# A change to a kernel

A Trainium2 kernel in raw Bass. Each change is traced through the code before it is run; then its result is given, and at the end why.

## The inputs

From the reference program:

~~~python
D_MODEL = 1024
BATCH = 1
SEQ = 1024
DEPTH = 1
HEAD_DIM = 64
N_ATT_HEADS = 6
N_KV_GROUPS = 2
ATT_WIDTH = N_ATT_HEADS * HEAD_DIM
KV_WIDTH = N_KV_GROUPS * HEAD_DIM
N_IDX_HEADS = 8
IDX_DIM = 32
TOPK_MAX = 256
Q_BLOCK = 128
CONV_CHANNELS = 384
SHORT_CONV_K = 3
N_CROSS_HEADS = 4
CROSS_WIDTH = N_CROSS_HEADS * HEAD_DIM
MEM_LEN = 256
N_BRANCHES = 3
D_FF = 2816
FFN_CONV_K = 3
ROPE_THETA = 500000.0
ROPE_FRACTION = 4
NORM_EPS = 1e-6
PROJ_SIZES = (ATT_WIDTH, KV_WIDTH, KV_WIDTH, N_IDX_HEADS * IDX_DIM, IDX_DIM, N_IDX_HEADS,
              3 * CONV_CHANNELS, CROSS_WIDTH, N_BRANCHES * D_MODEL)
PROJ_WIDTH = sum(PROJ_SIZES)
N_MIXERS = 2
N_MEM = 256
MEM_HEADS = 4
MEM_HD = 64
SB_HEADS = 12
SB_HD = 64
SB_BLOCK = 128
HG_HEADS = 6
HG_DK = 128
HG_DV = 128
HG_CHUNK = 64
D_FF_2 = 4 * D_MODEL
D_MIX = SB_HEADS * SB_HD + MEM_HEADS * MEM_HD
SB_PROJ = 3 * SB_HEADS * SB_HD + MEM_HEADS * MEM_HD
N_LAYERS_A = (DEPTH + N_MIXERS - 1) // N_MIXERS
LN_EPS = 1e-5
def setup_inputs(seed=0):
    out = dict(first_inputs(seed))
    for name, value in second_inputs(seed + 1).items():
        if name != "x":
            out[name + "_2"] = value
    return out
def setup_inputs(seed=0):
    import zlib
    import numpy as np
    out = dict(_drawn_inputs(seed))
    spreads = {}
    factors = {'b_gate': 8.0, 'g_mem': 8.0, 'g_ffn': 4.074, 'g_final': 2.702, 'ln_ffn_b_2': 2.782}
    for name, (base, spread) in spreads.items():
        noise = np.random.default_rng([zlib.crc32(name.encode()), seed]).standard_normal(out[name].shape)
        drawn = base * np.exp(spread * noise) if base else spread * noise
        out[name] = __import__('jax').numpy.asarray(drawn.astype(out[name].dtype))
    for name, factor in factors.items():
        out[name] = (out[name] * factor).astype(out[name].dtype)
    return out
~~~

## The kernel

This version passes the check below. Parts that the changes do not touch are left out, as marked.

~~~python
from contextlib import ExitStack
import numpy as np
import concourse.bass as bass
from concourse import mybir
F32 = mybir.dt.float32
F32R = mybir.dt.float32r
ACT = mybir.ActivationFunctionType
ALU = mybir.AluOpType
AX = mybir.AxisListType
P = 128
S = 1024
D = 1024
KB = D // P
TB = S // P
MEM = 256
HD = 64
ATT_H, GROUPS = 6, 2
IDX_H, IDX_D = 8, 32
TOPK = 256
# ... lines 20 to 26 left out
SCALE = HD ** -0.5
IDX_SCALE = (IDX_H * IDX_D) ** -0.5
NEG = -1e30
TAKEN = -3e38
# ... lines 31 to 37 left out
T_MEM = 8
T_CONV = 14
T_GATE = 23
# ... lines 41 to 78 left out
def logits_at(s, j):
    first, last = DSA_X0[s - 2] - 1, DSA_X0[s - 1] - 2
# ... lines 81 to 90 left out
    step, half, rows = (HD, HD // 8, P) if t >= T_K else (IDX_D, IDX_D // 8, IDX_D if t == T_KI else P)
# ... lines 92 to 120 left out
def cols(h):
    return slice(0, S) if h is None else slice(512 * h, 512 * h + 512)
def place(norm, k, h):
    ps = pieces(norm)
    return ps.index((k, h)) if (k, h) in ps else ps.index((k, None))
def squares_before(norm, k=0, h=None):
    return sum(len(pieces(n)) for n in range(1, norm)) + (place(norm, k, h) if k else 0)
def added_before(norm, k=0, h=None):
    return (sum(1 <= p[0] < KB - 1 for n in range(1, norm) for p in pieces(n))
            + (sum(1 <= p[0] < KB - 1 for p in pieces(norm)[:place(norm, k, h)]) if k else 0))
def summed_before(norm, k=0, h=None):
# ... lines 132 to 137 stand in the diff
    body(0)
    with eng.Fori(1, n) as i:
        body(i)
def build(nc, io, out):
    with ExitStack() as ctx:
        base = (nc.sbuf_base + 31) // 32 * 32
        def at(name, shape, dtype, kib):
            return nc.alloc_sbuf_tensor_at(name, shape, dtype, offset=base + int(kib * 1024))
        def sem(name):
            return ctx.enter_context(nc.semaphore(name))
# ... lines 148 to 152 left out
        a_hi = at("a_hi", [P, KB, S], F32R, 24)
        a_lo = at("a_lo", [P, KB, S], F32R, 56)
        T = at("T", [P, 4, S], F32, 88)
        mats = {name: at(name, [P, P], F32, kib) for name, kib in MATRICES.items()}
        ident, ones = mats["ident"], mats["ones"]
# ... lines 158 to 161 left out
        Y0 = 112
        k_f = at("k_f", [P, S], F32, Y0)
        q_f = at("q_f", [P, 3, S], F32, Y0 + 4)
        v_f = at("v_f", [P, TB, P], F32, Y0 + 16)
        score = at("score", [P, score_at(TB)], F32, Y0 + 20)
        rope_tab = at("rope_tab", [P, 4, S], F32, Y0 + 20)
        x_in = at("x_in", [P, KB, S], F32, Y0 + 38)
        qi_f = at("qi_f", [P, 2, S], F32, Y0 + 38)
        ki_f = at("ki_f", [P, S], F32, Y0 + 46)
        qc_f = at("qc_f", [P, 2, S], F32, Y0 + 98)
        x_squares = at("x_squares", [P, KB, 512], F32, Y0 + 74)
# ... lines 173 to 184 stand in the diff
        yc_hi = at("yc_hi", [P, 3, S], F32R, Y0 + 74)
        yc_lo = at("yc_lo", [P, 3, S], F32R, Y0 + 86)
        gates = at("gates", [P, 4, S], F32, Y0 + 38)
        ya_f = at("ya_f", [P, 3, S], F32, Y0 + 38)
        ya_hi = at("ya_hi", [P, 3, S], F32R, Y0 + 58)
        ya_lo = at("ya_lo", [P, 3, S], F32R, Y0 + 70)
        back = at("back", [P, 4, S], F32, Y0 + 82)
        kk_hi = [at(f"kk_hi{g}", [P, S], F32R, Y0 + (98, 102)[g]) for g in range(GROUPS)]
        kk_lo = [at(f"kk_lo{g}", [P, S], F32R, Y0 + (106, 54)[g]) for g in range(GROUPS)]
# ... lines 194 to 210 left out
        def par(name, k=0):
            return small[:, SMALL[name] + k:SMALL[name] + k + 1]
        own_sum, own_total, own_square = tiny[:, 232:240], tiny[:, 240:248], tiny[:, 248:256]
        row_max, neg_max = tiny[:, 0:8], tiny[:, 8:16]
        row_least = neg_max
        row_sum, inv_sum = tiny[:, 16:24], tiny[:, 24:32]
        std, rstd = tiny[:, 32:40], tiny[:, 40:48]
        best = tiny[:, 48:96].rearrange("p (b e) -> p b e", e=8)
        taps_act, taps_dve = tiny[:, 96:96 + 6 * FG], tiny[:, 128:128 + 6 * FG]
        wi_f = tiny[:, 160:160 + TB * IDX_H].rearrange("p (i h) -> p i h", h=IDX_H)
        dense = ctx.enter_context(nc.psum_tensor("dense", [P, 2, S], F32))
        side = ctx.enter_context(nc.psum_tensor("side", [P, 2, S], F32))
        weights_loaded = [sem(f"weights_loaded{r}") for r in range(RAW)]
        weights_rounded, weights_split = sem("weights_rounded"), sem("weights_split")
        tile_done, first_done = sem("tile_done"), sem("first_of_two_done")
        sums_free = pair("sums_free")
# ... lines 227 to 239 left out
        parts = {n: (sem(n + "_rounded"), sem(n + "_split")) for n in (
            "h", "mem", "ym", "yc", "ya", "merged", "h2", "hidden", "x2", "mem2", "y2", "x3", "hidden2")}
        yc_ready = sem("conv_out_ready")
# ... lines 243 to 248 left out
        mturned = sem("mem_values_turned")
        lg_ready, lg_max, lg_exp, lg_p = sem("logits_ready"), sem("row_max_ready"), sem("exp_ready"), sem("probs_ready")
        lg_t, lg_tc, lg_o, lg_oc = (sem("probs_turned"), sem("probs_copied"), sem("heads_ready"), sem("heads_copied"))
# ... lines 252 to 257 left out
        conv_used = sem("conv_gate_used")
# ... lines 259 to 301 left out
        def emptied(eng, u, i=0, per=0):
            eng.wait_ge(sums_free[u % 2], i * (per // 2) + (u // 2 + 1))
# ... lines 304 to 312 left out
        def meet(eng, me, count):
            count[0] += 1
            eng.drain().then_inc(met[me], 1)
            for other in met:
                if other != me:
                    eng.wait_ge(met[other], count[0])
# ... lines 319 to 414 left out
        def _(pe):
            met_n = [0]
            def halves(psum, s, width=S):
                return [psum[:, s, c:min(c + 512, width)] for c in range(0, width, 512)]
            def product(slot, outs, hi, lo, blocks, at_block=0, ready=None, begin=0, end=True, order=range(KB)):
                for b in range(begin, blocks):
                    k = order[b]
                    w = slice(P * (at_block + k), P * (at_block + k) + P)
                    stop = end and b == blocks - 1
                    if ready is not None:
                        pe.wait_ge(ready, b + 1)
                    for c, o in enumerate(outs):
                        x = slice(c * 512, c * 512 + o.shape[-1])
                        pe.matmul(o, w_hi[:, slot, w], hi[:, k, x], start=b == 0, stop=False)
                        pe.matmul(o, w_hi[:, slot, w], lo[:, k, x], start=False, stop=False)
                    for c, o in enumerate(outs):
                        x = slice(c * 512, c * 512 + o.shape[-1])
                        last = pe.matmul(o, w_lo[:, slot, w], hi[:, k, x], start=False, stop=stop)
                return last
            def tile(t, u, hi=a_hi, lo=a_lo, blocks=KB, width=S, at_block=0, ready=None, i=0, per=(0, 0),
                     done=tile_done):
                s = u % 2
                if u >= 2:
                    pe.wait_ge(sums_free[s], i * (per[1] // 2) + u // 2)
                pe.wait_ge(weights_split, i * per[0] + (t + 1))
                product(t % 2, halves(dense, s, width), hi, lo, blocks, at_block, ready).then_inc(done, 1)
# ... lines 441 to 463 left out
            def first_two(t, u, ready, sums=None, spread=None, sums_at=2, spread_at=6, lag=4):
                for n in range(KB + lag):
# ... lines 466 to 469 left out
                    for m in range(2):
# ... lines 471 to 473 left out
                        if b == 0:
                            if u + m >= 2:
                                pe.wait_ge(sums_free[(u + m) % 2], (u + m) // 2)
                            pe.wait_ge(weights_split, t + m + 1)
# ... lines 478 to 480 left out
                for m in range(2):
# ... lines 482 to 485 left out
                    last.then_inc(tile_done, 1)
# ... lines 487 to 509 left out
            def last_two(norm, t, u, sums):
                for m in range(2):
                    pe.wait_ge(sums_free[(u + m) % 2], (u + m) // 2)
                    pe.wait_ge(weights_split, t + m + 1)
                    half_product(t + m, half_bank(norm, KB - 2 + m, 0), a_hi, a_lo, 0, 0, KB, KB).then_inc(half_tile, 1)
# ... lines 515 to 517 left out
                half_product(t, o, a_hi, a_lo, 1, 3, KB, KB).then_inc(tile_done, 1)
                spread(norm, 0)
                half_product(t + 1, half_bank(norm, KB - 1, 1), a_hi, a_lo, 1, 0, KB, KB).then_inc(tile_done, 1)
# ... lines 521 to 525 left out
            def memory_spread():
                pe.wait_ge(mem_diag, 1)
                pe.matmul(side[:, 1, 0:MEM], ones[:, :], T[:, 2, 0:MEM], start=True, stop=True).then_inc(mem_spread, 1)
# ... lines 529 to 531 left out
            for t in range(T_KI, T_MEM):
# ... lines 533 to 537 left out
                if t == 2:
                    pe.wait_ge(sums_free[0], 1)
                    pe.wait_ge(weights_split, t + 1)
                    product(0, halves(dense, 0), a_hi, a_lo, KB // 2, end=False)
                    memory_spread()
                    product(0, halves(dense, 0), a_hi, a_lo, KB, begin=KB // 2).then_inc(tile_done, 1)
                    pe.wait_ge(mem_scaled, KB)
                    emptied(pe, T_KI)
                    for b in range(TB):
                        last = pe.matmul(side[:, 0, b * IDX_H:b * IDX_H + IDX_H], T[:, 0, b * P:b * P + P],
                                         small[:, SMALL["pick_wi"]:SMALL["pick_wi"] + IDX_H], start=True, stop=True,
                                         skip_group_check=True)
                    last.then_inc(wi_turned, 1)
            def memory_block(t, b):
                if b == 0:
                    pe.wait_ge(sums_free[t % 2], t // 2)
                    pe.wait_ge(weights_split, t + 1)
# ... lines 555 to 557 left out
                if b == KB - 1:
                    last.then_inc(tile_done, 1)
# ... lines 560 to 563 left out
            for b in range(TB):
                last = pe.transpose(side[:, 1, b * P:b * P + P], T[:, T_V % 2, b * P:b * P + P], ident[:, :])
            last.then_inc(att_v_turned, 1)
            pe.wait_ge(idx_split, 1 + IDX_H)
            for n in range(IDX_STEPS):
                i, h = TOPK // P + n // IDX_H, n % IDX_H
                q = slice(i * P - TOPK, i * P - TOPK + P)
                if n >= 2:
                    pe.wait_ge(rel_ready, n - 1)
                if n == 1:
                    pe.wait_ge(att_v_taken, 1)
                for c in range(0, P * (i + 1), 512):
                    e = min(P * (i + 1), c + 512)
                    last = pe.matmul(side[:, n % 2, c:e], qi_stack[0:STACK, h, q], ki_stack[0:STACK, c:e], start=True, stop=True)
                last.then_inc(idx_ready, 1)
                m = n + BEFORE_INDEX
                if m < IDX_STEPS:
                    memory_block(T_MEM + m // KB, m % KB)
            pe.wait_ge(rel_ready, IDX_STEPS)
            def probs_turn(n, n0, blocks):
                pe.wait_ge(lg_p, n0 + n + 1)
                if n >= 2:
                    pe.wait_ge(lg_oc, n0 + n - 1)
                for b in range(blocks):
                    last = pe.transpose(dense[:, n % 2, b * P:b * P + P], T[:, n % 2, b * P:b * P + P], ident[:, :])
                last.then_inc(lg_t, 1)
            def memory(u_kv, qc, n0):
                emptied(pe, u_kv + 2)
                emptied(pe, u_kv + 3)
                for mt in range(2):
                    for j in range(2):
                        last = pe.transpose(side[:, 0, mt * MEM + j * P:mt * MEM + j * P + P],
                                            vm_t[:, j, mt * P:mt * P + P], ident[:, :])
                last.then_inc(mturned, 1)
                meet(pe, "pe", met_n)
                for n in range(TB + 2):
                    if n < TB:
                        if n >= 2:
                            pe.wait_ge(lg_exp, n0 + n - 1)
                        for h in range(4):
                            o = 512 * (h % 2) + MEM * (h // 2)
                            r = slice(HD * (h % 2), HD * (h % 2) + HD)
                            last = pe.matmul(side[:, n % 2, o:o + MEM], qc[r, h // 2, n * P:n * P + P], km_f[r, h // 2, :],
                                             start=h < 2, stop=True, skip_group_check=True)
                        last.then_inc(lg_ready, 1)
                    if 1 <= n <= TB:
                        probs_turn(n - 1, n0, KB)
                    if n >= 2:
                        b = n - 2
                        pe.wait_ge(lg_tc, n0 + b + 1)
                        for h in range(4):
                            q = 2 * (h % 2) + h // 2
                            for mt in range(2):
                                last = pe.matmul(dense[:, b % 2, h * P:h * P + P], vm_f[:, mt, h // 2 * P:h // 2 * P + P],
                                                 T[:, 2 + b % 2, (2 * q + mt) * P:(2 * q + mt) * P + P],
# ... lines 619 to 627 stand in the diff
                        t = T_GATE + 4 * j + c
                        if c < 3:
                            tile(t, t, i=i, per=(8, 8))
# ... lines 631 to 637 stand in the diff
                            product(t % 2, halves(side, j), ym_hi, ym_lo, 2, at_block=3).then_inc(tile_done, 1)
            repeat(pe, 4, gate_blocks)
            pe.wait_ge(k_low, GROUPS)
            for s in range(2):
                pe.wait_ge(branch_free[s], 4)
                emptied(pe, T_ATT - 2 + s)
            def att_logits(n):
                s, j = n // REP, n % REP
                i, g = DSA_PLAN[s]
                pe.wait_ge(q_low, s + 1)
                if n >= 2:
                    pe.wait_ge(d_least, n - 1)
                for c in range(0, P * (i + 1), 512):
                    e = min(P * (i + 1), c + 512)
                    pe.matmul(side[:, n % 2, c:e], qq[:, s % DSA_QUERIES, j, :], kk_hi[g][:, c:e], start=True, stop=False)
                    last = pe.matmul(side[:, n % 2, c:e], qq[:, s % DSA_QUERIES, j, :], kk_lo[g][:, c:e], start=False, stop=True)
# ... lines 654 to 680 left out
            pe.wait_ge(weights_split, T_ATT + 1)
            pe.wait_ge(parts["ya"][1], TB // 2)
            half_product(T_ATT, dense[:, T_ATT % 2, cols(0)], ya_hi, ya_lo, 0, 0, 3, 3)
            pe.wait_ge(d_taken, DSA_STEPS)
            pe.wait_ge(parts["ya"][1], TB)
            half_product(T_ATT, dense[:, T_ATT % 2, cols(1)], ya_hi, ya_lo, 1, 0, 3, 3).then_inc(first_done, 1)
            for n in range(KB // 2):
# ... lines 688 to 692 left out
                product(t % 2, halves(side, n % 2), ya_hi, ya_lo, 3, at_block=3).then_inc(tile_done, 1)
# ... lines 694 to 699 left out
            def feed(t0, u0, ups, hidden, blocks, per, begin, n0, halve=False):
                def group(i):
# ... lines 702 to 708 left out
                    pe.wait_ge(weights_split, i * per[0] + (t + 1))
                    for m in range(2):
                        u = u0 + ups + m
                        pe.wait_ge(sums_free[u % 2], i * (per[1] // 2) + u // 2)
                        if m == 0:
                            pe.wait_ge(hidden, i * blocks + (n0 + blocks - 1))
                        product(t % 2, halves(dense, u % 2), b_hi, b_lo, blocks - 1, m * blocks, end=False)
                    pe.wait_ge(hidden, i * blocks + (n0 + blocks))
                    for m in range(2):
                        product(t % 2, halves(dense, (u0 + ups + m) % 2), b_hi, b_lo, blocks, m * blocks, begin=blocks - 1
                                ).then_inc(tile_done if m else first_done, 1)
# ... lines 720 to 740 left out
            def project(p, c, half, begin, end):
                t = T_SB + 3 * p + c
                if begin == 0:
                    if half == 0:
                        pe.wait_ge(weights_split, t + 1)
# ... lines 746 to 789 left out
            def values(u):
                head, kind, b = u // HEAD_STEPS, u % HEAD_STEPS // 4, 3 - u % 4
                c0, kb = P * b if kind < 2 else 0, b + 4 * (kind == 1)
                first = u % 4 == 0 and kind < 2
# ... lines 794 to 800 left out
                pe.matmul(o, sv[:, head % 3, kb, :], wt_lo[:, u % 2, c0:512], start=False, stop=group_end(u) is not None,
                          skip_group_check=True).then_inc(pv_done, 1)
# ... lines 803 to 857 left out
        def _(act):
            met_n = [0]
# ... lines 860 to 874 left out
            def high(norm, k, h, src, which):
                act.wait_ge(scaled, KB * (2 * norm + h) + k + 1)
                act.activation(a_hi[:, k, cols(h)], src[:, cols(h)], ACT.Copy).then_inc(parts[which][0], 1)
            def shift(norm, k, h, bias, which):
                act.wait_ge(scaled, KB * (2 * norm + h) + k + 1)
                act.activation(x_res[:, k, cols(h)], third(k)[:, cols(h)], ACT.Identity, bias=par(bias, k)).then_inc(shifted, 1)
                act.drain()
                if which is None:
                    act.dma_start(out[:, k, cols(h)], x_res[:, k, cols(h)]).then_inc(out_stored, 16)
                else:
                    act.activation(a_hi[:, k, cols(h)], x_res[:, k, cols(h)], ACT.Copy).then_inc(parts[which][0], 1)
# ... lines 886 to 907 left out
            def swap_rows(t):
                act.drain()
# ... lines 910 to 922 left out
            for t in range(T_KI, T_MEM):
                act.wait_ge(tile_done, t + 1)
                if t >= 2:
                    act.wait_ge(roped, t - 1)
                act.activation(T[:, t % 2, :], dense[:, t % 2, :], ACT.Copy).then_inc(sums_free[t % 2], 1)
                if t < T_V and t != 1:
                    swap_rows(t)
                if t == 1:
                    act.wait_ge(mem_own, 1)
                    act.activation(std[:, 0:2], own_sum[:, 0:2], ACT.Sqrt, bias=EPS_RMS, scale=1.0 / D).then_inc(mem_std, 1)
                    for k in range(KB):
                        act.wait_ge(mem_scaled, k + 1)
                        act.activation(m_hi[:, k, :], m_in[:, k, :], ACT.Copy).then_inc(parts["mem"][0], 1)
# ... lines 936 to 938 left out
            def memory_copy(t, u, n, qc):
                act.wait_ge(tile_done, t + 1)
                dst, width = (km_f[:, n, :], MEM) if n < 2 else (vm_t[:, n - 2, :], MEM) if n < 4 else (qc[:, n - 4, :], S)
                act.activation(dst, dense[:, u % 2, 0:width], ACT.Copy).then_inc(sums_free[u % 2], 1)
            for n in range(IDX_STEPS):
# ... lines 944 to 951 left out
                act.activation(T[:, n % 2, 0:P * (i + 1)], side[:, n % 2, 0:P * (i + 1)], ACT.Relu).then_inc(rel_ready, 1)
# ... lines 953 to 955 left out
            def memory(yf, y0, n0):
                meet(act, "act", met_n)
                for n in range(TB + 2):
                    if n < TB:
                        act.wait_ge(lg_max, n0 + n + 1)
                        if n >= 2:
                            act.wait_ge(lg_t, n0 + n - 1)
                        for q in range(4):
                            e = 4 * (n % 2) + q
                            last = act.activation(T[:, n % 2, q * MEM:q * MEM + MEM], side[:, n % 2, q * MEM:q * MEM + MEM],
                                                  ACT.Exp, bias=neg_max[:, e:e + 1], scale=SCALE,
                                                  accum_out=row_sum[:, e:e + 1])
                        last.then_inc(lg_exp, 1)
                    if 1 <= n <= TB:
                        copy_turned(n - 1, n0, S)
                    if n >= 2:
                        b = n - 2
                        act.wait_ge(lg_o, n0 + b + 1)
                        heads = dense[:, b % 2, 0:512].rearrange("p (j e q) -> p j e q", j=2, e=2)
                        for e in range(2):
                            r = slice(HD * e, HD * e + HD)
                            last = act.activation(yf[r, y0:y0 + 2, b * P:b * P + P], heads[r, :, e, :], ACT.Copy)
                        last.then_inc(lg_oc, 1)
            def copy_turned(n, n0, width):
                act.wait_ge(lg_t, n0 + n + 1)
# ... lines 981 to 991 stand in the diff
                    act.wait_ge(d_ready, REP * (s - DSA_QUERIES + 1))
                act.activation(qq[group_rows(g), s % DSA_QUERIES, :, :], q_f[group_rows(g), :, i * P:i * P + P], ACT.Copy,
                               scale=-SCALE).then_inc(q_high, 1)
            for g in range(GROUPS):
# ... lines 996 to 1009 stand in the diff
            def gate_blocks(i):
                first = isinstance(i, int)
                for j in range(2):
                    t = T_GATE + 4 * j
                    for c in range(3):
                        b = SMALL["b_gate"] + 3 * j + c
                        act.activation(bias_now[:, :], small[:, b:b + 1] if first else small[:, bass.ds(i * 6 + b, 1)], ACT.Copy)
                        act.drain()
                        act.wait_ge(tile_done, i * 8 + (t + c + 1))
                        dst = T[:, j, :] if c == 0 else gates[:, 2 * j + c - 1, :]
                        if not first and c == 0:
                            act.wait_ge(gate_spilled[j], i * 16)
                        if not first and c == 1:
                            act.wait_ge(part_spilled[j], i * 16)
                        act.activation(dst, dense[:, (t + c) % 2, :], ACT.Sigmoid, bias=bias_now[:, :]
                                       ).then_inc(sums_free[(t + c) % 2], 1)
                        act.drain()
                        if c == 0:
                            act.dma_start(spill_gate[bass.ds(i * 2 + j, 1)].rearrange("a p s -> p (a s)")
                                          if not first else spill_gate[j], T[:, j, :]).then_inc(gate_spilled[j], 16)
                    act.wait_ge(part_ready, i * 2 + (j + 1))
                    act.dma_start(spill_part[bass.ds(i * 2 + j, 1)].rearrange("a p s -> p (a s)")
                                  if not first else spill_part[j], gates[:, 2 * j, :]).then_inc(part_spilled[j], 16)
# ... lines 1033 to 1037 left out
            def exponentials(n):
                e = n % 8
                act.wait_ge(d_least, n + 1)
                act.activation(strip_of(n), strip_of(n), ACT.Exp, bias=row_least[:, e:e + 1], scale=-1.0,
                               accum_out=row_sum[:, e:e + 1]).then_inc(d_exp, 1)
# ... lines 1043 to 1047 left out
            for x in range(len(DSA_TURNS) + DSA_LAG + 1):
                if x < len(DSA_TURNS):
# ... lines 1050 to 1052 left out
                    act.activation(pt[:, x % 4, :], att_turn_bank(x), ACT.Copy).then_inc(d_copied, 1)
# ... lines 1054 to 1072 left out
            for j in range(KB):
# ... lines 1074 to 1076 left out
                act.activation(a_hi[:, j, :], T[:, j % 2, :], ACT.Copy).then_inc(parts["merged"][0], 1)
# ... lines 1078 to 1081 left out
            act.activation(m_hi[:, :, :], m_in[:, :, :], ACT.Copy).then_inc(parts["mem2"][0], 1)
# ... lines 1083 to 1099 left out
            def gated(i, t0, n_f, f0, per):
                cols = SMALL["taps_ff"] + 6 * f0
                act.drain()
                act.activation(taps_act[:, 0:6 * n_f], small[:, bass.ds(i * (6 * FG) + cols, 6 * n_f)]
                               if not isinstance(i, int) else small[:, cols:cols + 6 * n_f], ACT.Copy)
                act.drain()
                for f in range(n_f):
                    for c in range(2):
                        t = t0 + 2 * f + c
                        u = gu[0] + 2 * f + c
                        act.wait_ge(tile_done, i * per + (t + 1))
# ... lines 1111 to 1113 left out
                        act.activation(T[:, slot, :], dense[:, u % 2, :], ACT.Copy,
                                       scale=taps_act[:, 6 * f + 3 * c + 2:6 * f + 3 * c + 3]).then_inc(tap_ready, 1)
# ... lines 1116 to 1155 left out
            def take_q(p, half):
# ... lines 1157 to 1161 left out
                for e in range(2):
                    if 2 * p + e >= 3:
                        act.wait_ge(z_ready, HEAD_STEPS * (2 * p + e - 2))
                    for d in range(2):
                        last = act.activation(qs_hi[HD * d:HD * d + HD, (2 * p + e) % 3, x], src[HD * e:HD * e + HD, :], ACT.Copy,
                                              scale=SCALE)
# ... lines 1168 to 1275 left out
        def _(dve):
            met_n = [0]
# ... lines 1278 to 1337 left out
            def low(dst, k, src, which, n):
                dve.wait_ge(parts[which][0], n)
                dve.tensor_tensor(dst[1], src, dst[0].bitcast(F32), ALU.subtract).then_inc(parts[which][1], 1)
# ... lines 1341 to 1368 left out
            dve.drain()
# ... lines 1370 to 1380 left out
            def rotate(t, dst, rows=P):
# ... lines 1382 to 1385 left out
                dve.drain()
                return dve.tensor_tensor(dst, dst, T[r, other, :], ALU.add)
            def stack_low(t):
                if t == T_KI:
                    dve.wait_ge(idx_round, 1)
                    dve.tensor_tensor(ki_stack[2 * IDX_D:STACK, :], ki_f[0:IDX_D, :], ki_stack[0:IDX_D, :].bitcast(F32),
                                      ALU.subtract).then_inc(idx_split, 1)
                    return
                for h in range(4):
                    n = 4 * (t - T_QI) + h
                    dve.wait_ge(idx_round, n + 2)
                    dve.tensor_tensor(qi_stack[IDX_D:2 * IDX_D, n, :], qi_f[IDX_D * h:IDX_D * h + IDX_D, t - T_QI, TOPK:S],
                                      qi_stack[0:IDX_D, n, :].bitcast(F32), ALU.subtract).then_inc(idx_split, 1)
# ... lines 1399 to 1401 left out
            dve.drain().then_inc(roped, 1)
# ... lines 1403 to 1408 left out
            dve.tensor_copy(v_f[:, :, :], side[:, 1, :].rearrange("p (b d) -> p b d", d=P)).then_inc(att_v_taken, 1)
            dve.memset(score[:, 0:score_at(2)], 0.0)
            for n in range(IDX_STEPS):
                i, h = TOPK // P + n // IDX_H, n % IDX_H
                w = P * (i + 1)
                sc = score[:, score_at(i):score_at(i) + w]
                dve.wait_ge(rel_ready, n + 1)
                if h == 0:
                    dve.tensor_scalar(sc, T[:, n % 2, 0:w], wi_f[:, i, h:h + 1], None, ALU.mult).then_inc(rel_used, 1)
                else:
                    dve.drain()
                    dve.scalar_tensor_tensor(sc, T[:, n % 2, 0:w], wi_f[:, i, h:h + 1], sc, ALU.mult, ALU.add
                                             ).then_inc(rel_used, 1)
            dve.drain()
# ... lines 1423 to 1426 left out
            dve.drain()
            def topk_round():
                for i in range(TOPK // P, TB):
                    dve.max(best[:, i - TOPK // P, :], score[:, score_at(i):score_at(i + 1)])
                dve.drain()
                for i in range(TOPK // P, TB):
                    sc = score[:, score_at(i):score_at(i + 1)]
                    dve.match_replace(sc, best[:, i - TOPK // P, :], sc, TAKEN)
                dve.drain()
            def memory(n0, layer):
                dve.wait_ge(mturned, layer + 1)
                dve.tensor_copy(vm_f[:, :, :], side[:, 0, 0:512].rearrange("p (m d) -> p m d", m=2))
                meet(dve, "dve", met_n)
                for n in range(TB):
                    e = 4 * (n % 2)
                    dve.wait_ge(lg_ready, n0 + n + 1)
                    dve.tensor_reduce(row_max[:, e:e + 4], side[:, n % 2, :].rearrange("p (q m) -> p q m", q=4), AX.X,
                                      ALU.max)
                    dve.drain()
                    dve.tensor_scalar(neg_max[:, e:e + 4], row_max[:, e:e + 4], -SCALE, None, ALU.mult
                                      ).then_inc(lg_max, 1)
                    dve.wait_ge(lg_exp, n0 + n + 1)
                    dve.reciprocal(inv_sum[:, e:e + 4], row_sum[:, e:e + 4])
                    dve.drain()
                    for q in range(4):
# ... lines 1452 to 1461 stand in the diff
                dve.scalar_tensor_tensor(qq[group_rows(1 - g), s % DSA_QUERIES, :, :], q_f[group_rows(g), :, i * P:i * P + P], -SCALE,
                                         qq[group_rows(g), s % DSA_QUERIES, :, :].bitcast(F32), ALU.mult, ALU.subtract
                                         ).then_inc(q_low, 1)
            for g in range(GROUPS):
                dve.wait_ge(k_round, g + 1)
                for half in (g, 1 - g):
# ... lines 1468 to 1493 stand in the diff
                for j in range(2):
                    t = T_GATE + 4 * j
                    for _ in range(4 if isinstance(i, int) and j else 3):
                        topk_round()
                    g1, g2 = gates[:, 2 * j, :], gates[:, 2 * j + 1, :]
                    dve.wait_ge(sums_free[(t + 2) % 2], i * 4 + ((t + 2) // 2 + 1))
                    dve.wait_ge(sums_free[(t + 1) % 2], i * 4 + ((t + 1) // 2 + 1))
                    dve.wait_ge(first_done, i * 2 + (j + 1))
                    dve.tensor_tensor(g1, dense[:, (t + 3) % 2, :], g1, ALU.mult).then_inc(sums_free[(t + 3) % 2], 1)
                    dve.wait_ge(tile_done, i * 8 + (t + 4))
                    dve.tensor_tensor(g2, side[:, j, :], g2, ALU.mult).then_inc(branch_free[j], 1)
                    dve.drain()
                    dve.tensor_tensor(g1, g1, g2, ALU.add).then_inc(part_ready, 1)
            repeat(dve, 4, gate_blocks)
            def mask(n):
                s, e = n // REP, n % 8
                i = DSA_PLAN[s][0]
                sc = score[:, score_at(i):score_at(i + 1)]
                if i >= TOPK // P and n % (REP * GROUPS) == 0:
                    dve.tensor_scalar(sc, sc, TAKEN / 2, -NEG, ALU.is_gt, ALU.mult)
                    dve.drain()
# ... lines 1515 to 1517 left out
                dve.tensor_tensor_reduce(out=strip_of(n), in0=side[:, n % 2, 0:P * (i + 1)], in1=sc, scale=1.0, scalar=-TAKEN,
                                         op0=ALU.add, op1=ALU.min, accum_out=row_least[:, e:e + 1]).then_inc(d_least, 1)
            def normalise(n):
# ... lines 1521 to 1523 left out
                dve.drain()
                dve.tensor_scalar(strip_of(n), strip_of(n), inv_sum[:, e:e + 1], None, ALU.mult).then_inc(d_probs, 1)
# ... lines 1526 to 1537 left out
            for j in range(KB + 1):
                if j < KB:
# ... lines 1540 to 1546 left out
                    else:
                        dve.wait_ge(tile_done, t + 1)
                    dve.tensor_tensor(T[:, j % 2, :], src, back[:, 2 * (j % 2), :], ALU.mult
                                      ).then_inc(sums_free[t % 2] if j % 2 == 0 else att_free[m % 2], 1)
                    dve.drain()
# ... lines 1552 to 1558 left out
            def evict_half(norm, k, h, u, add):
                c = cols(h)
                if h is None:
                    add(k, c, dense[:, u % 2, :]).then_inc(sums_free[u % 2], 1)
# ... lines 1563 to 1565 left out
                add(k, c, half_bank(norm, k, h)).then_inc(half_evicted if h == 0 else sums_free[u % 2], 1)
            def add_out(k, h):
                if k % (KB // 2) == 0:
                    dve.wait_ge(x_back, 32 if k else 16)
                if h != 0:
                    dve.wait_ge(tile_done, T_WO + k + 1)
# ... lines 1572 to 1845 left out
        at = 0
# ... lines 1847 to 1914 left out
    for n, half in ((0, 4), (2, 8)):
# ... lines 1916 to 1955 left out
~~~

## The check

Each version is built for the chip and then run in the instruction-level simulator with its race detector on. The run must end, and the outputs must be finite and agree with the reference within bounds. A version can fail by a data race, a semaphore race, a deadlock, NaN or inf, wrong values, a read of memory that it has not written, or a refusal by the build. The simulator fills memory that was never written with NaN and refuses most reads of bytes that still belong to an earlier tile.

## Change 1, to the kernel above

~~~diff
--- before.py
+++ after.py
@@ -132,6 +132,11 @@
     return added_before(norm, k, h) - added_before(3)
 def halves_before(norm, k=0):
     return sum(NORM_SPLIT[n] for n in range(1, norm)) + (k - (KB - NORM_SPLIT[norm]) if k else 0)
+CONV_TILES = 9
+TOPK_OPS = 2 * (TB - TOPK // P)
+TOPK_CONV = 7
+def topk_before(c):
+    return 8 + (TOPK_CONV * TOPK_OPS - 8) * c // CONV_TILES
 def score_at(i):
     return P * (i * (i + 1) // 2)
 def repeat(eng, n, body):
@@ -173,12 +178,12 @@
         mem_squares = at("mem_squares", [P, KB, MEM], F32, Y0 + 90)
         m_hi = at("m_hi", [P, KB, MEM], F32R, Y0 + 74)
         m_lo = at("m_lo", [P, KB, MEM], F32R, Y0 + 82)
-        ym_f = at("ym_f", [P, 2, S], F32, Y0 + 74)
+        mem_probs = at("mem_probs", [P, 4, S], F32, Y0 + 38)
         ym_hi = at("ym_hi", [P, 2, S], F32R, Y0 + 58)
         ym_lo = at("ym_lo", [P, 2, S], F32R, Y0 + 66)
-        km_f = at("km_f", [P, 2, MEM], F32, Y0 + 90)
-        vm_f = at("vm_f", [P, 2, MEM], F32, Y0 + 92)
-        vm_t = at("vm_t", [P, 2, MEM], F32, Y0 + 94)
+        km_f = at("km_f", [P, 2, MEM], F32, Y0 + 94)
+        vm_f = at("vm_f", [P, 2, MEM], F32, Y0 + 96)
+        vm_t = at("vm_t", [P, 2, MEM], F32, Y0 + 90)
         m_in = at("m_in", [P, KB, MEM], F32, Y0 + 98)
         ki_stack = at("ki_stack", [P, S], F32R, Y0 + 106)
         qi_stack = at("qi_stack", [P, IDX_H, IDX_S], F32R, Y0 + 50)
@@ -619,9 +624,50 @@
                                                  start=h == 0 and mt == 0, stop=mt == 1, skip_group_check=True)
                         last.then_inc(lg_o, 1)
                 meet(pe, "pe", met_n)
-            memory(T_MEM, qc_f, 0)
-            for t in range(T_CONV, T_GATE):
-                tile(t, t)
+            def memory_logits(n):
+                pe.wait_ge(lg_exp, n) if n else pe.wait_ge(sums_free[1], (T_CONV - 1) // 2 + 1)
+                for h in range(4):
+                    o, r = 512 * (h % 2) + MEM * (h // 2), slice(HD * (h % 2), HD * (h % 2) + HD)
+                    last = pe.matmul(side[:, 0, o:o + MEM], qc_f[r, h // 2, n * P:n * P + P], km_f[r, h // 2, :],
+                                     start=h < 2, stop=True, skip_group_check=True)
+                last.then_inc(lg_ready, 1)
+            def memory_turn(n):
+                pe.wait_ge(lg_p, n + 1)
+                if n:
+                    pe.wait_ge(parts["ym"][1], n)
+                for b in range(KB):
+                    last = pe.transpose(side[:, 1, b * P:b * P + P], mem_probs[:, n % 2, b * P:b * P + P], ident[:, :])
+                last.then_inc(lg_t, 1)
+            def memory_values(n):
+                pe.wait_ge(lg_tc, n + 1)
+                for h in range(4):
+                    q = 2 * (h % 2) + h // 2
+                    for mt in range(2):
+                        last = pe.matmul(side[:, 1, h * P:h * P + P], vm_f[:, mt, h // 2 * P:h // 2 * P + P],
+                                         mem_probs[:, 2 + n % 2, (2 * q + mt) * P:(2 * q + mt) * P + P],
+                                         start=h == 0 and mt == 0, stop=mt == 1, skip_group_check=True)
+                last.then_inc(lg_o, 1)
+            for c in range(CONV_TILES):
+                t = T_CONV + c
+                pe.wait_ge(sums_free[t % 2], t // 2)
+                pe.wait_ge(weights_split, t + 1)
+                product(t % 2, halves(dense, t % 2), a_hi, a_lo, 3, end=False)
+                if c:
+                    memory_turn(c - 1)
+                product(t % 2, halves(dense, t % 2), a_hi, a_lo, 6, begin=3, end=False)
+                if c:
+                    memory_values(c - 1)
+                else:
+                    emptied(pe, T_MEM + 2)
+                    emptied(pe, T_MEM + 3)
+                    for mt in range(2):
+                        for j in range(2):
+                            last = pe.transpose(side[:, 1, mt * MEM + j * P:mt * MEM + j * P + P],
+                                                vm_t[:, j, mt * P:mt * P + P], ident[:, :])
+                    last.then_inc(mturned, 1)
+                if c < TB:
+                    memory_logits(c)
+                product(t % 2, halves(dense, t % 2), a_hi, a_lo, KB, begin=6).then_inc(tile_done, 1)
             def gate_blocks(i):
                 for j in range(2):
                     for c in range(4):
@@ -631,7 +677,7 @@
                         else:
                             if isinstance(i, int) and j == 0:
                                 pe.wait_ge(parts["yc"][1], 3)
-                                pe.wait_ge(parts["ym"][1], 2)
+                                pe.wait_ge(parts["ym"][1], TB)
                             tile(t, t, hi=yc_hi, lo=yc_lo, blocks=3, i=i, per=(8, 8), done=first_done)
                             if not isinstance(i, int):
                                 pe.wait_ge(branch_free[j], i)
@@ -981,11 +1027,45 @@
                 if n >= 2:
                     act.wait_ge(lg_o, n0 + n - 1)
                 act.activation(T[:, 2 + n % 2, 0:width], dense[:, n % 2, 0:width], ACT.Copy).then_inc(lg_tc, 1)
-            memory(ym_f, 0, 0)
-            act.drain()
-            for k in range(2):
-                act.activation(ym_hi[:, k, :], ym_f[:, k, :], ACT.Copy).then_inc(parts["ym"][0], 1)
-            meet(act, "act", met_n)
+            def memory_exponentials(n):
+                act.wait_ge(lg_max, n + 1)
+                if n >= 2:
+                    act.wait_ge(lg_t, n - 1)
+                for q in range(4):
+                    e = 4 * (n % 2) + q
+                    last = act.activation(mem_probs[:, n % 2, q * MEM:q * MEM + MEM], side[:, 0, q * MEM:q * MEM + MEM],
+                                          ACT.Exp, bias=neg_max[:, e:e + 1], scale=SCALE, accum_out=row_sum[:, e:e + 1])
+                last.then_inc(lg_exp, 1)
+            def memory_turned(n):
+                act.wait_ge(lg_t, n + 1)
+                if n >= 2:
+                    act.wait_ge(lg_o, n - 1)
+                act.activation(mem_probs[:, 2 + n % 2, :], side[:, 1, :], ACT.Copy).then_inc(lg_tc, 1)
+            def memory_high(n):
+                act.wait_ge(lg_o, n + 1)
+                heads = side[:, 1, 0:512].rearrange("p (j e q) -> p j e q", j=2, e=2)
+                for e in range(2):
+                    r = slice(HD * e, HD * e + HD)
+                    last = act.activation(ym_hi[r, :, n * P:n * P + P], heads[r, :, e, :], ACT.Copy)
+                last.then_inc(parts["ym"][0], 1)
+            act.preload_act_table_set("exp_and_others")
+            for c in range(CONV_TILES):
+                t, j = T_CONV + c, c // 3
+                if c:
+                    memory_turned(c - 1)
+                    if c % 3 == 0:
+                        act.wait_ge(yc_ready, j)
+                        act.activation(yc_hi[:, j - 1, :], T[:, 2, :], ACT.Copy).then_inc(parts["yc"][0], 1)
+                    memory_high(c - 1)
+                if c < TB:
+                    memory_exponentials(c)
+                if c % 3 == 0:
+                    act.wait_ge(tile_done, t + 1)
+                    if j:
+                        act.wait_ge(conv_used, j)
+                    act.activation(T[:, 0, :], dense[:, t % 2, :], ACT.Copy).then_inc(sums_free[t % 2], 1)
+            act.wait_ge(yc_ready, 3)
+            act.activation(yc_hi[:, 2, :], T[:, 2, :], ACT.Copy).then_inc(parts["yc"][0], 1)
             def round_queries(s):
                 i, g = DSA_PLAN[s]
                 if s >= DSA_QUERIES:
@@ -996,14 +1076,6 @@
                 for half in (g, 1 - g):
                     last = act.activation(kk_hi[g][group_rows(half), :], k_f[group_rows(g), :], ACT.Copy)
                 last.then_inc(k_round, 1)
-            for j in range(3):
-                t = T_CONV + 3 * j
-                act.wait_ge(tile_done, t + 1)
-                if j:
-                    act.wait_ge(conv_used, j)
-                act.activation(T[:, 0, :], dense[:, t % 2, :], ACT.Copy).then_inc(sums_free[t % 2], 1)
-                act.wait_ge(yc_ready, j + 1)
-                act.activation(yc_hi[:, j, :], T[:, 2, :], ACT.Copy).then_inc(parts["yc"][0], 1)
             act.wait_ge(parts["yc"][1], 3)
             for s in range(DSA_QUERIES):
                 round_queries(s)
@@ -1452,10 +1524,81 @@
                         pq = T[:, n % 2, q * MEM:q * MEM + MEM]
                         last = dve.tensor_scalar(pq, pq, inv_sum[:, e + q:e + q + 1], None, ALU.mult)
                     last.then_inc(lg_p, 1)
-            memory(0, 0)
-            for k in range(2):
-                low((ym_hi[:, k, :], ym_lo[:, k, :]), k, ym_f[:, k, :], "ym", k + 1)
-            meet(dve, "dve", met_n)
+            def topk_op(n):
+                half, i = n // (TB - TOPK // P) % 2, TOPK // P + n % (TB - TOPK // P)
+                if n % (TB - TOPK // P) == 0:
+                    dve.drain()
+                sc = score[:, score_at(i):score_at(i + 1)]
+                if half == 0:
+                    dve.max(best[:, i - TOPK // P, :], sc)
+                else:
+                    dve.match_replace(sc, best[:, i - TOPK // P, :], sc, TAKEN)
+            def memory_max(n):
+                e = 4 * (n % 2)
+                dve.wait_ge(lg_ready, n + 1)
+                dve.tensor_reduce(row_max[:, e:e + 4], side[:, 0, :].rearrange("p (q m) -> p q m", q=4), AX.X, ALU.max)
+                dve.drain()
+                dve.tensor_scalar(neg_max[:, e:e + 4], row_max[:, e:e + 4], -SCALE, None, ALU.mult).then_inc(lg_max, 1)
+            def memory_normalise(n):
+                e = 4 * (n % 2)
+                dve.wait_ge(lg_exp, n + 1)
+                dve.reciprocal(inv_sum[:, e:e + 4], row_sum[:, e:e + 4])
+                dve.drain()
+                for q in range(4):
+                    pq = mem_probs[:, n % 2, q * MEM:q * MEM + MEM]
+                    last = dve.tensor_scalar(pq, pq, inv_sum[:, e + q:e + q + 1], None, ALU.mult)
+                last.then_inc(lg_p, 1)
+            def memory_low(n):
+                dve.wait_ge(parts["ym"][0], n + 1)
+                heads = side[:, 1, 0:512].rearrange("p (j e q) -> p j e q", j=2, e=2)
+                for e in range(2):
+                    r, q = slice(HD * e, HD * e + HD), slice(n * P, n * P + P)
+                    last = dve.tensor_tensor(ym_lo[r, :, q], heads[r, :, e, :], ym_hi[r, :, q].bitcast(F32), ALU.subtract)
+                last.then_inc(parts["ym"][1], 1)
+            def conv_products(j):
+                t = T_CONV + 3 * j
+                emptied(dve, t)
+                dve.wait_ge(tile_done, t + 2)
+                dve.tensor_tensor(T[:, 1, :], dense[:, (t + 1) % 2, :], T[:, 0, :], ALU.mult
+                                  ).then_inc(sums_free[(t + 1) % 2], 1)
+                dve.drain().then_inc(conv_used, 1)
+                dve.tensor_scalar(T[:, 2, :], T[:, 1, :], par("taps_short", 3 * j + 2), None, ALU.mult)
+                for d in (1, 2):
+                    dve.drain()
+                    dve.scalar_tensor_tensor(T[:, 2, d:S], T[:, 1, 0:S - d], par("taps_short", 3 * j + 2 - d), T[:, 2, d:S],
+                                             ALU.mult, ALU.add)
+            def conv_outputs(j):
+                t = T_CONV + 3 * j
+                dve.drain()
+                dve.wait_ge(tile_done, t + 3)
+                dve.tensor_tensor(T[:, 2, :], dense[:, (t + 2) % 2, :], T[:, 2, :], ALU.mult
+                                  ).then_inc(sums_free[(t + 2) % 2], 1)
+                dve.drain().then_inc(yc_ready, 1)
+            for n in range(topk_before(0)):
+                topk_op(n)
+            dve.wait_ge(mturned, 1)
+            dve.tensor_copy(vm_f[:, :, :], side[:, 1, 0:512].rearrange("p (m d) -> p m d", m=2))
+            for c in range(CONV_TILES):
+                j = c // 3
+                if c < TB:
+                    memory_max(c)
+                if c:
+                    memory_low(c - 1)
+                first = topk_before(c)
+                for n in range(first, first + 2):
+                    topk_op(n)
+                if c < TB:
+                    memory_normalise(c)
+                if c % 3 == 0 and c:
+                    low((yc_hi[:, j - 1, :], yc_lo[:, j - 1, :]), j - 1, T[:, 2, :], "yc", j)
+                if c % 3 == 1:
+                    conv_products(j)
+                if c % 3 == 2:
+                    conv_outputs(j)
+                for n in range(first + 2, topk_before(c + 1)):
+                    topk_op(n)
+            low((yc_hi[:, 2, :], yc_lo[:, 2, :]), 2, T[:, 2, :], "yc", 3)
+            dve.drain()
             def split_queries(s):
                 i, g = DSA_PLAN[s]
                 dve.wait_ge(q_high, s + 1)
@@ -1468,26 +1611,6 @@
                     last = dve.tensor_tensor(kk_lo[g][group_rows(half), :], k_f[group_rows(g), :],
                                              kk_hi[g][group_rows(g), :].bitcast(F32), ALU.subtract)
                 last.then_inc(k_low, 1)
-            for j in range(3):
-                t = T_CONV + 3 * j
-                with dve.Fori(0, 3 if j == 2 else 2):
-                    topk_round()
-                emptied(dve, t)
-                dve.wait_ge(tile_done, t + 2)
-                dve.tensor_tensor(T[:, 1, :], dense[:, (t + 1) % 2, :], T[:, 0, :], ALU.mult
-                                  ).then_inc(sums_free[(t + 1) % 2], 1)
-                dve.drain().then_inc(conv_used, 1)
-                dve.tensor_scalar(T[:, 2, :], T[:, 1, :], par("taps_short", 3 * j + 2), None, ALU.mult)
-                for d in (1, 2):
-                    dve.drain()
-                    dve.scalar_tensor_tensor(T[:, 2, d:S], T[:, 1, 0:S - d], par("taps_short", 3 * j + 2 - d), T[:, 2, d:S],
-                                             ALU.mult, ALU.add)
-                dve.drain()
-                dve.wait_ge(tile_done, t + 3)
-                dve.tensor_tensor(T[:, 2, :], dense[:, (t + 2) % 2, :], T[:, 2, :], ALU.mult
-                                  ).then_inc(sums_free[(t + 2) % 2], 1)
-                dve.drain().then_inc(yc_ready, 1)
-                low((yc_hi[:, j, :], yc_lo[:, j, :]), j, T[:, 2, :], "yc", j + 1)
             for s in range(DSA_QUERIES):
                 split_queries(s)
             def gate_blocks(i):
~~~

### Trace

1. Hunks in order.
 - Constants: `CONV_TILES` 9, `TOPK_OPS` 12, `TOPK_CONV` 7, `topk_before`.
 - Layout: `ym_f` goes; `mem_probs` enters at Y0+38; `km_f`, `vm_f`, `vm_t` move to Y0+94, +96, +90.
 - PE: the call `memory(T_MEM, qc_f, 0)` and the conv tiles become one loop over `c`, with logits in `side[:, 0]`, turns and values in `side[:, 1]`, and conv sums in `dense`.
 - PE gate: the wait on `parts["ym"][1]` goes from 2 to `TB`.
 - ACT: `memory(ym_f, 0, 0)`, the two ym roundings, one meet and the conv loop become the `c` loop.
 - DVE: `memory(0, 0)`, the ym lows, one meet and the conv loop with its `Fori` become `topk_op`, `memory_*` and `conv_*`.

2. Top-k count: `topk_before(0)` = 8 and `topk_before(9)` = 84. The old loops ran 2+2+3 = 7 rounds of 12 operations, also 84. Each trip adds 8 or 9, so `range(first, first + 2)` stays inside its share. A drain stands at every n%6 == 0, so `best` is complete before `match_replace`. This closes.

3. Layout in KiB from Y0: `mem_probs` 38–54, `ym_hi` 58–66, `ym_lo` 66–74, `yc_hi` 74–86, `yc_lo` 86–98, `vm_t` 90–92, `km_f` 94–96, `vm_f` 96–98, `qc_f` 98–106. Does `yc_lo` destroy live memory operands? `yc_lo[:, 1]` (90–94) is written at c=6; PE read `vm_t` at c=0 and DVE waited for `mturned`. `yc_lo[:, 2]` (94–98) is written after `parts["yc"][0]` reaches 3. ACT raises that after `memory_high(7)`, which waited for `lg_o` 8, so the last reads of `km_f` and `vm_f` are over.

4. `mem_probs` covers `qi_f`, `ki_f` and the first 4 KiB of `qi_stack` (50–74). ACT's first exp there follows its last Relu of the index loop, whose input is PE's last index product. PE had waited for `idx_split`, which follows the reads of `qi_f` and `ki_f`. `gates` takes the same bytes later, after ACT has seen `lg_o` 8. No overlap in time is found.

5. Operands at c=0. PE waits `sums_free[0]` >= 7 (even tiles through 12), and logits wait `sums_free[1]` >= 7 (odd tiles through 13), so `km_f` and both halves of `qc_f` are written. `emptied` for tiles 10 and 11 covers `vm_t`. DVE copies `vm_f` from `side[:, 1]` after `mturned`, and the drain in `memory_max` completes it before `lg_p` 1 lets PE overwrite that slot.

6. PSUM. Logits heads 0 and 2 use rows 0–63 and the first bank of `side[:, 0]`; heads 1 and 3 use rows 64–127 and the second. Row tiles therefore never share a bank. `start=h < 2` clears each bank once and, per the Trainium skill's page on PSUM, the second head finds clear bits and overwrites. In `memory_values` only the first product of the bank starts, and mt=1 adds to its own columns. Logits n waits `lg_exp` n, after max and exp have read the slot. `memory_turn(n)` waits `parts["ym"][1]` >= n, and DVE reached that only after ACT's `memory_high`, so the two engines' reads of `side[:, 1]` are serial.

7. Is there a cycle inside the loop?
 - c=0: logits 0, max, exp, normalise give `lg_p` 1; tile 14 goes out through ACT to `sums_free[0]` = 8.
 - c=1: turn 0, ACT copy, values 0, ACT high, logits 1, DVE max 1, low 0, exp and normalise 1; tile 15 is evicted by `conv_products(0)`.
 - c=3, t=17: PE needs `sums_free[1]` >= 8, supplied by tile 15. ACT waits `yc_ready` 1, raised by DVE at c=2 after `tile_done` 17.
 - c=4, t=18: `sums_free[0]` >= 9 comes from `conv_outputs(0)`.
 - c=8: turn 7 and values 7 run, `if c < TB` skips logits, and `conv_outputs(2)` waits `tile_done` 23, which PE gives.
 Every wait is met by earlier work.

8. Parity buffers. `mem_probs[:, n % 2]` is rewritten after `lg_t` n-1, and slots 2 and 3 after `lg_o` n-1. `neg_max` of n is written after DVE saw `lg_exp` n-1. `row_sum` of n is written after `lg_max` n+1, which follows the reciprocal of n-2. All close. T[:, 2] is read by ACT and by `low` before `conv_products` of the next j rewrites it.

9. Removed blocks and what they carried: two meets per engine for PE, ACT and DVE, which stay equal among these three. Whether there are other meet participants is left out of the print. The increments per block of the old first memory pass were `lg_ready`, `lg_max`, `lg_exp`, `lg_p`, `lg_t`, `lg_tc`, `lg_o`, `lg_oc`, 8 each. The new loop raises the first seven 8 times. Who raises `lg_oc` now? In the old ACT `memory`, `last.then_inc(lg_oc, 1)` did; the new `memory_high` ends with `then_inc(parts["ym"][0], 1)`. Nothing in the new code raises `lg_oc`.

10. Does anyone still wait on it? `def memory(u_kv, qc, n0)` on PE, `memory(yf, y0, n0)` on ACT and `memory(n0, layer)` on DVE are kept, with `dve.wait_ge(mturned, layer + 1)` and parts `mem2` and `y2`. They serve the second layer's memory heads; the call line itself is left out. Its `n0` follows from the counts: the first pass used 0 and left 8 in every counter, so waits such as `act.wait_ge(lg_max, n0 + n + 1)` only order anything with n0 = 8. The `layer + 1` form shows that the counters continue rather than restart. The diff does not alter that call.

11. Second pass with n0 = 8 and `lg_oc` = 0. PE at n=3 issues logits 3, then `probs_turn(2, 8, KB)`, which has `pe.wait_ge(lg_oc, n0 + n - 1)`, i.e. `lg_oc` >= 9. Before the change 8 stood there and ACT's copy for b=0 made 9. Now that copy makes 1. PE had already issued values for b=0 at n=2, so ACT reaches `lg_oc` = 1 and then, at its n=3, runs exponentials and waits in `copy_turned(2)` for `lg_t` >= 11, which PE raises only after the blocked wait. PE waits for 9, ACT for PE, DVE for further logits. No later release exists.

12. Could an unseen line raise `lg_oc` by 8? The old arithmetic needed exactly 8 from the first pass, now deleted, so an extra 8 elsewhere would have made the old wait worthless. None is visible.

13. Ranking: the first layer's new loop traces clean. The certain fault on every schedule is the lost `lg_oc` base of 8, met at the third turn of the second memory pass. The forecast is a hang there, with the unprinted call as the remaining uncertainty.

Verdict before the run: it deadlocks (chance of passing: 8 in 100).

### Result

The version deadlocked.

~~~text
DeadlockException: Deadlock detected!
simulate(): machine quiescent with 41 timeline(s) still parked — deadlock:
  core 0 I-12191: parked on SemWait { wait: SyncWait { sync_type: semaphore, id: 192, ant_name: Some("probs_turned"), wait_mode: sem_ge_imm, wait_value: Some(11), wait_reg: None }, receive_overhead_ns: 4 }
  core 0 I-15658: parked on SemWait { wait: SyncWait { sync_type: semaphore, id: 188, ant_name: Some("logits_ready"), wait_mode: sem_ge_imm, wait_value: Some(13), wait_reg: None }, receive_overhead_ns: 7 }
  core 0 I-17165: parked on SemWait { wait: SyncWait { sync_type: semaphore, id: 103, ant_name: Some("weights_split"), wait_mode: sem_ge_reg, wait_value: None, wait_reg: Some("SP_tmp_153") }, receive_overhead_ns: 0 }
  core 0 I-310: parked on SemWait { wait: SyncWait { sync_type: semaphore, id: 104, ant_name: Some("tile_done"), wait_mode: sem_ge_reg, wait_value: None, wait_reg: Some("Pool_tmp_294") }, receive_overhead_ns: 8 }
  core 0 I-6188: parked on SemWait { wait: SyncWait { sync_type: semaphore, id: 195, ant_name: Some("heads_copied"), wait_mode: sem_ge_imm, wait_value: Some(9), wait_reg: None }, receive_overhead_ns: 29 }
[cut]
~~~

## Trying a fix

Steps 9 to 11 found this fault. The message shows ACT parked on `probs_turned` 11, which is 8+2+1, DVE on `logits_ready` 13, which is 8+4+1, and a wait for `heads_copied` 9 from `probs_turn(2, 8, KB)`. The removed `lg_oc` increments must return, one per block in `memory_high`.

~~~diff
--- before.py
+++ after.py
@@ -1049,4 +1049,5 @@
                     last = act.activation(ym_hi[r, :, n * P:n * P + P], heads[r, :, e, :], ACT.Copy)
                 last.then_inc(parts["ym"][0], 1)
+                act.drain().then_inc(lg_oc, 1)
             act.preload_act_table_set("exp_and_others")
             for c in range(CONV_TILES):
~~~

`memory_high` runs for blocks 0 to 7, so `lg_oc` is 8 when the second pass begins, and its first head copy makes the awaited 9. All the increments come from ACT in program order, and the drain waits on no semaphore, so it adds no cycle. The remaining risk is a fault that the deadlock hid, likely the new places of `km_f` and `vm_f` against second-layer buffers in left-out lines. That keeps the chance below certainty. Chance of passing: 79 in 100.

The patched version passed the check.

The run confirms that eight restored increments end the deadlock; it was not run on a chip. The patch cures the fault. It also adds order on ACT: no first-pass wait needs the drain after each `memory_high`. "must return" is too strong: by the code, `pe.wait_ge(lg_oc, n - 1)` in `probs_turn` would match the counts too. The forecast's risk about second-layer buffers guessed at left-out lines.

## Why change 1 failed

A threshold must match the increments that the program still makes, which the code gives: `probs_turn` adds one `n0` to both counters on which it waits, `lg_p` and `lg_oc`. Before the change, the first pass's `last.then_inc(lg_oc, 1)`, once in each of the `TB` blocks, kept that base true for `lg_oc` as well. A chip would be harmed too, since the Trainium skill's page on debugging hangs lists unsatisfiable semaphore waits as a cause; not run there.

The trace in hindsight. The forecast was right. Step 9 decided it, with the finding "Nothing in the new code raises `lg_oc`", and step 11 turned it into the blocked wait. Step 10 inferred n0 = 8 because "the call line itself is left out"; the printed wait values bear that inference out. Step 12 argued from what is visible that no unseen line adds 8 to `lg_oc`; the parked wait settles that too. The patched version still contains the new first-layer loop that steps 2 to 8 traced, and its pass supports those steps in the simulator.

To carry over. When a block that raised a shared counting semaphore is replaced, list each counter it raised and recompute every later absolute wait on it, above all in a kept helper that adds one base such as `n0` to all its counters.
